# A change to a kernel

A Trainium2 kernel in Tile. Each change is traced through the code before it is run; then its result is given, and at the end why.

## The inputs

From the reference program:

~~~python
D_MODEL = 1024
BATCH = 1
SEQ = 512
DEPTH = 1
HEAD_DIM = 64
BLOCK = 128
EPS = 1e-6
NEG_INF = -1e30
SWA_Q_HEADS = 8
SWA_KV_HEADS = 2
SWA_WINDOW = 128
DIL_PATTERNS = ((128, 1), (512, 4), (2048, 16))
N_DIL = 3
DIL_HEADS = 4
SSM_GROUP = 16
SSM_GROUPS = 32
SSM_WIDTH = SSM_GROUP * SSM_GROUPS
SSM_STATE = 64
DT_MIN = 1e-3
DT_MAX = 1e-1
N_BRANCH = 3
FFN_DIM = 2816
CONV_WIDTH = 3
A_Q = SWA_Q_HEADS * HEAD_DIM
A_KV = SWA_KV_HEADS * HEAD_DIM
B_Q = N_DIL * DIL_HEADS * HEAD_DIM
B_KV = DIL_HEADS * HEAD_DIM
GATE_W = N_BRANCH * D_MODEL
IN_SPLITS = (A_Q, A_KV, A_KV, B_Q, B_KV, B_KV, SSM_WIDTH, GATE_W)
IN_WIDTH = A_Q + 2 * A_KV + B_Q + 2 * B_KV + SSM_WIDTH + GATE_W
kernel_name = "hybrid_swa_dilated_s5_gated_block"
~~~

The reference program's inputs, by name, type and shape:

~~~text
x: float32 [1, 512, 1024]
norm_mix: float32 [1, 1024]
w_in: float32 [1, 1024, 5632]
attn_sinks: float32 [1, 8]
ssm_lambda_re: float32 [1, 32, 64]
ssm_lambda_im: float32 [1, 32, 64]
ssm_log_dt: float32 [1, 32]
ssm_b_re: float32 [1, 32, 64, 16]
ssm_b_im: float32 [1, 32, 64, 16]
ssm_c_re: float32 [1, 32, 16, 64]
ssm_c_im: float32 [1, 32, 16, 64]
ssm_d: float32 [1, 512]
w_glu: float32 [1, 512, 512]
b_glu: float32 [1, 512]
w_branch_a: float32 [1, 512, 1024]
w_branch_b: float32 [1, 256, 1024]
w_branch_c: float32 [1, 512, 1024]
w_out: float32 [1, 1024, 1024]
norm_ffn: float32 [1, 1024]
w_up: float32 [1, 1024, 5632]
conv_w: float32 [1, 3, 5632]
conv_b: float32 [1, 5632]
w_down: float32 [1, 2816, 1024]
norm_final: float32 [1024]
~~~

## The kernel

This version passes the check below. Parts that the changes do not touch are left out, as marked.

~~~python
import math
from contextlib import ExitStack
import concourse.bass as bass
import concourse.tile as tile
from concourse import mybir
from concourse._compat import with_exitstack
from concourse.masks import make_identity
F32 = mybir.dt.float32
F32R = mybir.dt.float32r
I32 = mybir.dt.int32
AF = mybir.ActivationFunctionType
ALU = mybir.AluOpType
AX = mybir.AxisListType
NWARM = 32
AUX_FIRST = (7, 11, 15, 19, 33, 35)
T = 512
DM = 1024
KD = DM // 128
NT = T // 128
FF = 2816
NF = FF // 128
EPS = 1e-6
NEG = -1e30
SCALE = 0.125
C_QA, C_KA, C_VA, C_QD, C_KD, C_VD, C_U, C_G = 0, 512, 640, 768, 1536, 1792, 2048, 2560
# ... lines 26 to 32 left out
):
    nc = tc.nc
    V, S, G, PE, SY = nc.vector, nc.scalar, nc.gpsimd, nc.tensor, nc.sync
    ctx.enter_context(tc.manual_schedule())
    const = ctx.enter_context(tc.tile_pool(name="const", bufs=1))
    st = ctx.enter_context(tc.tile_pool(name="st", bufs=4))
    hp_ = ctx.enter_context(tc.tile_pool(name="hT", bufs=1))
    yp = ctx.enter_context(tc.tile_pool(name="y8k", bufs=3))
    sl = ctx.enter_context(tc.tile_pool(name="sl", bufs=46))
    dr = ctx.enter_context(tc.tile_pool(name="dr", bufs=2, space=bass.MemoryType.DRAM))
    psp = ctx.enter_context(tc.tile_pool(name="psp", bufs=2, space=bass.MemoryType.PSUM))
    PSB = {"mm": 2, "sc": 2, "pt": 2, "o": 2}
    def slot(shape, dt=F32, name="s"):
        return sl.tile(shape, dt, tag="s", name=name)
    def y8(shape, dt=F32, name="y"):
        return yp.tile(shape, dt, tag="y8", name=name)
    def bank(tag, shape=(128, 512), name=None):
        return psp.tile(list(shape), F32, tag=tag, bufs=PSB[tag], name=name or tag)
    def cst(shape, name, dt=F32):
        return const.tile(shape, dt, name=name)
    def copy_act(o, i, scale=None):
        if scale is None:
            S.activation(o, i, AF.Copy)
        else:
            S.activation(o, i, AF.Copy, scale=scale)
    class Chunk:
        def __init__(self, loads, pieces):
            self.loads, self.defs, self.p = loads, pieces, {}
            self.own = pieces[0][2] is not None
        def load(self):
            self.raw = st.tile([128, 2048], F32, tag="raw", bufs=2, name="raw")
            for dst, src in self.loads:
                SY.dma_start(dst(self.raw), src)
        def split(self, i, hi_eng=None, lo_eng=None):
            shape, pairs, mk = self.defs[i]
            hi, lo = (mk or piece)(shape, "whi"), (mk or piece)(shape, "wlo")
            for view, src in pairs:
                r = src(self.raw)
                if hi_eng is None:
                    copy_act(view(hi), r)
                else:
                    hi_eng.tensor_copy(view(hi), r)
                (lo_eng or V).tensor_tensor(view(lo), r, view(hi).bitcast(F32), op=ALU.subtract)
            self.p[i] = (hi, lo)
    def piece(shape, tag):
        return st.tile(shape, F32R, tag=tag, name=tag)
    def full(t):
        return t
    def cols(w, c0, nl=1):
        def v(r):
            return r[:, :].rearrange("p (k n) -> p k n", n=256)
        wv = w.rearrange("(k p) n -> p k n", p=128)
        n = KD // nl
        c = Chunk([(lambda r, i=i: v(r)[:, i * n:i * n + n, :], wv[:, i * n:i * n + n, c0:c0 + 256])
                   for i in range(nl)],
                  [([128, 4, 256], [(lambda t: t[:, :, :], lambda r, i=i: v(r)[:, 4 * i:4 * i + 4, :])], None)
                   for i in range(2)])
        c.get = lambda k, a: tuple(t[:, k % 4, a * 128:a * 128 + 128] for t in c.p[k // 4])
        return c
    def qcols(w, cc):
        def v(r):
            return r[:, :].rearrange("p (k g n) -> p k g n", g=2, n=128)
        def src(r, i, j):
            return v(r)[:, 4 * i:4 * i + 4].rearrange("p k g (j d) -> p k j g d", j=2)[:, :, j, :, :]
# ... lines 97 to 106 left out
    def rows(nk, n, loads):
        pc = 1024 // nk
        def v(r):
            return r[:, :].rearrange("p (k n) -> p k n", n=n)
        c = Chunk([(lambda r, d=d: d(v(r)), s) for d, s in loads],
                  [([128, nk, pc], [(lambda t: t[:, :, :], lambda r, i=i: v(r)[:, :, i * pc:(i + 1) * pc])], None)
                   for i in range(n // pc)])
        def get(k, a):
            o = a * 128 % pc
            return tuple(t[:, k, o:o + 128] for t in c.p[a * 128 // pc])
        c.get = get
        return c
    def krows(w, k0, nk, c0, mk=None):
        def v(r):
            return r[:, 0:nk * 512].rearrange("p (k n) -> p k n", n=512)
        c = Chunk([(v, w.rearrange("(k p) n -> p k n", p=128)[:, k0:k0 + nk, c0:c0 + 512])],
                  [([128, 2, 512], [(lambda t: t[:, :, :], lambda r, i=i: v(r)[:, 2 * i:2 * i + 2, :])], None)
                   for i in range(nk // 2)] if mk is None else
                  [([128, 1, 512], [(lambda t: t[:, :, :], lambda r, i=i: v(r)[:, i:i + 1, :])], mk)
                   for i in range(nk)])
        n = 2 if mk is None else 1
        c.get = lambda k: tuple(t[:, k % n, :] for t in c.p[k // n])
        return c
    class Sum:
        def __init__(self, k0, nk, col, row):
            self.k0, self.nk, self.col, self.row = k0, nk, col, row
            self.src = w_down[0].rearrange("(k h p) n -> p k h n", h=2, p=128)
            self.defs, self.p, self.own, self.plus = [1], {}, False, None
            self.raw, self.next, self.summed = None, None, False
        def block(self, col, row):
            return self.src[:, self.k0:self.k0 + self.nk, row, col * 512:col * 512 + 512]
        def load(self):
            self.raw = raw_tile(self.nk)
            SY.dma_start(self.raw, self.block(self.col, self.row))
            if self.acc:
                G.dma_start(self.raw, self.block(*self.acc), accum_op=ADD)
        def sum(self):
            if self.plus is not None and not self.acc and not self.summed:
                V.tensor_tensor(self.raw, self.raw, self.plus.raw, op=ADD)
            self.summed = True
        def split(self, i, hi_eng=None, lo_eng=None):
            r = self.raw
            self.sum()
            hi, lo = (piece([128, 2, 512], n)[:, 0:self.nk, :] for n in ("whi", "wlo"))
            copy_act(hi, r)
            if self.next is not None and self.next.raw is not None:
                self.next.sum()
            V.tensor_tensor(lo, r, hi.bitcast(F32), op=SUB)
            self.p[0] = (hi, lo)
        def get(self, k):
            return tuple(t[:, k, :] for t in self.p[0])
    def mm3(ps, w, xh, xl, first, last):
        wh, wl = w
        PE.matmul(ps, wh, xh, start=first, stop=False)
        PE.matmul(ps, wh, xl, start=False, stop=False)
        PE.matmul(ps, wl, xh, start=False, stop=last)
    def mm3m(ps, xh, xl, w, first, last):
        wh, wl = w
        PE.matmul(ps, xh, wh, start=first, stop=False)
        PE.matmul(ps, xh, wl, start=False, stop=False)
        PE.matmul(ps, xl, wh, start=False, stop=last)
    def tile_mm(ps, w, c, nk, act, o=slice(0, T)):
        for k in range(nk):
            xh, xl = act(k)
            mm3(ps[:, o], w.get(k, c), xh[:, o], xl[:, o], k == 0, k == nk - 1)
# ... lines 172 to 175 left out
    def add(chunk, fn):
        units.append((chunk, fn))
        return len(units) - 1
    def before(u, *fns):
        plan.setdefault(u, []).extend(fns)
# ... lines 181 to 190 left out
        def load_to(n):
            while state["loaded"] < min(n, len(order)):
                if isinstance(order[state["loaded"]], Sum) and rn[0] >= 4 and not RB:
                    return
                order[state["loaded"]].load()
                state["loaded"] += 1
# ... lines 197 to 234 left out
    def emit(fn):
        if deferring[0]:
            queue.append(fn)
        else:
            fn()
    def pump(n):
        for _ in range(min(n, len(queue))):
            queue.pop(0)()
    def ts(o, i, s1, op0, s2=None, op1=None):
        if op1 is None:
            emit(lambda: V.tensor_scalar(o, i, s1, None, op0=op0))
        else:
            emit(lambda: V.tensor_scalar(o, i, s1, s2, op0=op0, op1=op1))
        return o
    def stt(o, a, s, b, op0, op1):
        emit(lambda: V.scalar_tensor_tensor(o, a, s, b, op0=op0, op1=op1))
        return o
    def tt(o, a, b, op, eng=None):
        emit(lambda: (eng or V).tensor_tensor(o, a, b, op=op))
        return o
# ... lines 255 to 262 left out
    def load_x(t):
        SY.dma_start(xa[t // 2][:, t % 2, :], x[0, t * 128:(t + 1) * 128, :])
# ... lines 265 to 293 left out
    hT = [hp_.tile([128, KD, T], F32R, tag=n, name=n) for n in ("hTh", "hTl")]
    stat = cst([128, 32], "stat")
    def rstd_of(dst, ss):
        V.tensor_scalar(dst, ss, 1.0 / DM, EPS, op0=ALU.mult, op1=ALU.add)
        G.tensor_tensor(dst, dst, mhalf.to_broadcast(list(dst.shape)), op=ALU.pow)
# ... lines 299 to 315 left out
    def square1(t):
        junk = st.tile([128, DM], F32, tag="whi", name="junk")
        S.activation(junk, xa[t // 2][:, t % 2, :], AF.Square, accum_out=stat[:, t:t + 1])
    def rstd1(t):
        rstd_of(stat[:, 4 + t:5 + t], stat[:, t:t + 1])
    def scale1(t):
        xv, rs = xa[t // 2][:, t % 2, :], stat[:, 4 + t:5 + t]
        if t % 2 == 0:
            V.tensor_scalar(xv, xv, rs, None, op0=ALU.mult)
        else:
            copy_act(xv[:, 512:], xv[:, 512:], scale=rs)
            V.tensor_scalar(xv[:, :512], xv[:, :512], rs, None, op0=ALU.mult)
    def trans1(pair, hook=lambda: None):
        to_hT(pair, [lambda k, i=i: xa[pair][:, i, k * 128:(k + 1) * 128] for i in range(2)], vcol[:, 0:8], hT,
              ("pt", "sc", "pt", "sc"), hook)
    def h_act(k):
        return hT[0][:, k, :], hT[1][:, k, :]
# ... lines 333 to 335 left out
    def u_first(c):
        for a in range(2):
            ups[c, a] = bank("mm" if c == 0 else "o")
        kh = KD // 2
        for kind, ks in ((0, range(KD)), (2, range(kh)), (1, range(KD)), (2, range(kh, KD))):
            for a in range(2):
                for k in ks:
                    w, xa_ = cu[c].get(k, a)[kind // 2], h_act(k)[kind % 2]
                    PE.matmul(ups[c, a][:, P0_], w, xa_[:, P0_], start=kind == 0 and k == 0,
                              stop=kind == 2 and k == KD - 1)
    def u_second(c):
        if c == 0:
            uT[0] = y8([128, 4, T], name="uT")
        for a in range(2):
            tile_mm(ups[c, a], cu[c], a, KD, h_act, P1_)
            copy_act(uT[0][:, 2 * c + a, :], ups[c, a])
# ... lines 352 to 357 left out
    def masks_pool():
        G.memset(maskA, 0.0)
        G.memset(maskB, 0.0)
        for m_, strict in ((maskA, 1), (maskB, 0)):
            G.affine_select(out=m_[:, 128:256], in_=m_[:, 128:256], pattern=[[-1, 128]], base=0,
                            channel_multiplier=1, compare_op=ALU.is_ge, fill=NEG)
            G.affine_select(out=m_[:, 0:128], in_=m_[:, 0:128], pattern=[[1, 128]], base=-strict,
                            channel_multiplier=-1, compare_op=ALU.is_ge, fill=NEG)
    def masks_dve():
        V.tensor_reduce(mod4, ident[:, :].rearrange("p (a b) -> p b a", b=4), axis=AX.X, op=ALU.add)
        V.tensor_scalar(mod4, mod4, -1.0, -NEG, op0=ALU.add, op1=ALU.mult)
        V.tensor_tensor(mask2[:, :].rearrange("p (a b) -> p a b", b=4),
                        maskB[:, 128:256].rearrange("p (a b) -> p a b", b=4),
                        mod4[:, None, :].to_broadcast([128, 32, 4]), op=ALU.min)
        V.tensor_scalar(nsink, sink, -1.0, None, op0=ALU.mult)
        V.tensor_reduce(i32, ident[:, :].rearrange("p (b c) -> p c b", c=32), axis=AX.X, op=ALU.add)
    cnt = [0]
    def tiny(n=16, dt=F32):
        cnt[0] += 1
        return cst([128, n], f"t{cnt[0]}", dt)[:, :]
    MUL, ADD, SUB = ALU.mult, ALU.add, ALU.subtract
    MAGIC = 12582912.0
    ex = [tiny() for _ in range(4)]
    exi = tiny(dt=I32)
    def exact_exp(o, i):
        c, k, r, p = ex
        ts(c, i, -87.0, ALU.max, 88.0, ALU.min)
        ts(k, c, 1.0 / math.log(2.0), MUL, MAGIC, ADD)
        ts(k, k, MAGIC, SUB)
        stt(r, k, -0.693359375, c, MUL, ADD)
        stt(r, k, 2.12194440e-4, r, MUL, ADD)
        ts(p, r, 1.0 / 5040.0, MUL)
        for f in (720.0, 120.0, 24.0, 6.0, 2.0, 1.0):
            stt(p, p, 1.0 / f, r, ADD, MUL)
        ts(exi, k, 127.0, ADD, 8388608.0, MUL)
        return stt(o, p, 1.0, exi.bitcast(F32), ADD, MUL)
    def exact_sincos(sn, cs, th):
        k, r, r2, s = ex
        ts(k, th, 2.0 / math.pi, MUL, MAGIC, ADD)
        ts(k, k, MAGIC, SUB)
        stt(r, k, -1.5703125, th, MUL, ADD)
        stt(r, k, -4.837512969970703125e-4, r, MUL, ADD)
# ... lines 400 to 411 left out
        ts(f, f, MAGIC, ADD)
        ts(f, f, MAGIC, SUB)
        q = stt(tiny(), f, -4.0, k, MUL, ADD)
        e1, e2, e3 = (ts(tiny(), q, float(v), ALU.is_equal) for v in (1, 2, 3))
# ... lines 416 to 427 left out
    def cmul(o, a, b, t, eng=None):
        tt(t[0], a[0], b[0], MUL, eng)
        tt(t[1], a[1], b[1], MUL, eng)
        tt(t[2], a[0], b[1], MUL, eng)
        tt(t[3], a[1], b[0], MUL, eng)
        tt(o[0], t[0], t[1], SUB, eng)
        tt(o[1], t[2], t[3], ADD, eng)
    pcol = cst([128, 48], "pcol")
# ... lines 436 to 440 left out
    def bc(v):
        return v[:, :, None].to_broadcast([128, 16, 16])
    def ssm_cols():
        pp = bank("o")
        PE.transpose(pp[:, 0:48], prow, ident[0:48, 0:48])
        V.tensor_copy(pcol, pp[:, 0:48])
    def ssm_cols2():
        pp = bank("sc")
        PE.transpose(pp[:, 0:48], vrow2, ident[0:48, 0:48])
        V.tensor_copy(vcol2, pp[:, 0:48])
        V.tensor_scalar(bglu_h, vcol2[:, 8:12], 0.5, None, op0=ALU.mult)
    def ssm_scalars():
# ... lines 453 to 468 left out
        tmp2 = tt(tiny(), nr, li, MUL)
        tt(fi, fi, tmp2, SUB)
        tt(fi, fi, den, MUL)
        tt(mag4, mag, mag, MUL)
        tt(mag4, mag4, mag4, MUL)
        deferring[0] = False
    def ssm_phase():
        ct, sq = tiny(), tiny(32)
        def csq(a):
            o = tiny(32)
            tt(sq, a, a, MUL, G)
            tt(ct, a[:, 0:16], a[:, 16:32], MUL, G)
            tt(o[:, 0:16], sq[:, 0:16], sq[:, 16:32], SUB, G)
            tt(o[:, 16:32], ct, ct, ADD, G)
            return o
# ... lines 484 to 500 left out
    def ssm_b():
        deferring[0] = True
        W.append(y8([128, 2, 4, 16, 16], name="W"))
        wt.extend(slot([128, 2, 16, 16], name="wt") for _ in range(2))
        cmul([W[0][:, i, 3] for i in range(2)], [b[:, :, :] for b in braw], [bc(fr), bc(fi)],
             [t[:, i] for t in wt for i in range(2)])
        for tau in (2, 1, 0):
            cmul([W[0][:, i, tau] for i in range(2)], [W[0][:, i, tau + 1] for i in range(2)], [bc(ar), bc(ai)],
                 [t[:, i] for t in wt for i in range(2)])
        deferring[0] = False
    def ssm_c():
        v0 = slot([128, 2, 16, 16], name="V0")
        for i in range(2):
            pb = bank("pt")
            for a in range(4):
                PE.transpose(pb[:, a * 128:(a + 1) * 128], craw[i][:, a].rearrange("r d p -> r (d p)"), ident)
            pbv = pb[:, :].rearrange("p (q g h) -> p q g h", g=2, h=16)
            for g in range(2):
                copy_act(v0[64 * g:64 * g + 64, i], pbv[64 * g:64 * g + 64, :, g, :])
        V0.extend(v0[:, i] for i in range(2))
        DI.append(slot([128, 16, 32], name="DI"))
        tt(DI[0], i32[:, None, :].to_broadcast([128, 16, 32]), dcol[:, :, None].to_broadcast([128, 16, 32]), MUL)
        for i in range(2):
            for g in range(2):
                p = slice(64 * g, 64 * g + 64)
                copy_act(V0b[i][p, :, g, :], V0[i][p], scale=None if i == 0 else -1.0)
    def ssm_cpow():
        Vw.append(y8([128, 2, 4, 16, 16], name="Vw"))
        vt = [slot([128, 2, 16, 16], name="vt") for _ in range(2)]
        prev = V0
        for k in range(4):
            nxt = [Vw[0][:, i, k] for i in range(2)]
            cmul(nxt, prev, [bc(ar), bc(ai)], [t[:, i] for t in vt for i in range(2)], G)
            prev = nxt
            if k in (2, 3):
                yield
    INJ, OB, TZ, US, BDs = {}, {}, {}, {}, []
    def expand(dst, src, j, scale=None):
        for g in range(2):
            p = slice(64 * g, 64 * g + 64)
            copy_act(dst[p, :, :, g, :], src[p].rearrange("p k (t j) h -> p t k j h", j=4)[:, :, :, j, :], scale=scale)
    def ssm_bd(j):
        for i in range(2):
            expand(BDs[j % 2][i], W[0][:, i], j)
        US[j] = slot([128, 4, 128], name="us")
        for tau in range(4):
            V.tensor_copy(US[j][32 * tau:32 * tau + 32],
                          uT[0][32 * j:32 * j + 32].rearrange("p t (c a) -> p t c a", a=4)[:, :, :, tau])
    def ssm_inj(j):
        bd = BDs[j % 2]
        INJ[j] = [slot([128, 4, 128], name="inj") for _ in range(2)]
        for i in range(2):
            pb = bank("pt")
            for t in range(4):
                PE.transpose(pb[:, t * 128:(t + 1) * 128],
                             bd[i][:, t].rearrange("p k g h -> p (k g h)"), ident)
            copy_act(INJ[j][i][:, :, :], pb[:, :].rearrange("p (t c) -> p t c", t=4))
        pk = bank("o", (128, 4, 32))
        for t in range(4):
            for i in range(2):
                PE.matmul(pk[:, t, :], bd[i][:, t].rearrange("p k g h -> p (k g h)"),
                          V0b[i][:, 4 * t + j].rearrange("p g h -> p (g h)"), start=(i == 0), stop=(i == 1))
        tz = TZ[j]
        for ti in range(4):
            for to in range(ti + 1, 4):
                b = 3 - (to - ti)
                copy_act(tz[32 * ti:32 * ti + 32, :, to, :], pk[32 * b:32 * b + 32, :, :])
        for ti in range(4):
            tt(tz[32 * ti:32 * ti + 32, :, ti, :], pk[96:128, :, :],
               DI[0][96:128].rearrange("p (t j) c -> p t j c", j=4)[:, :, j, :], ADD)
    def ssm_ob(j):
        for i in range(2):
            expand(OB[j][i], Vw[0][:, i], j, None if i == 0 else -1.0)
    yS = []
    Es, Xs, A4s = {}, {}, {}
    def ssm_e(j):
        def v(tab):
            return tab.rearrange("p (t j) b -> p t j b", j=4)[:, :, j, :]
        b = [v(t)[:, :, None, :].to_broadcast([128, 4, 8, 16]) for t in eb]
        a = [v(t)[:, :, :, None].to_broadcast([128, 4, 8, 16]) for t in ea]
        E = [slot([128, 4, 8, 16], name="E") for _ in range(2)]
        t0 = slot([128, 4, 8, 16], name="et")
        tt(E[0], b[0], a[0], MUL, G)
        tt(t0, b[1], a[1], MUL, G)
        tt(E[0], E[0], t0, SUB, G)
        tt(E[1], b[0], a[1], MUL, G)
        tt(t0, b[1], a[0], MUL, G)
        tt(E[1], E[1], t0, ADD, G)
        Es[j] = [e[:, :, :, :].rearrange("p t a b -> p (t a b)") for e in E]
        A4s[j] = slot([128, 4, 128], name="a4")
        V.tensor_copy(A4s[j], mag4.rearrange("p (t j) -> p t j", j=4)[:, :, j:j + 1].to_broadcast([128, 4, 128]))
        V.memset(A4s[j][:, :, 0:1], 0.0)
    def ssm_m1(j):
# ... lines 594 to 606 left out
        tt(zr, zr, a, ADD, G)
        tt(zi, zi, b, SUB, G)
        a4 = A4s.pop(j)[:, :, :].rearrange("p t c -> p (t c)")
        V.tensor_tensor_scan(a, a4, zr, 0.0, op0=MUL, op1=ADD)
        V.tensor_tensor_scan(b, a4, zi, 0.0, op0=MUL, op1=ADD)
        yield
        X = [slot([128, 4, 128], name="X") for _ in range(2)]
        x3 = slot([128, 512], name="xt")[:, :]
        def sh(v):
            return v.rearrange("p (t c) -> p t c", c=128)[:, :, 0:127]
# ... lines 617 to 619 left out
        tt(x3, b, Ei, MUL)
        tt(X[0][:, :, 1:128], sh(zr), sh(x3), SUB, G)
        tt(zi, a, Ei, MUL)
        tt(b, b, Er, MUL)
# ... lines 624 to 626 left out
    def ssm_m2(j):
        if not yS:
            yS.append(y8([128, 4, T], name="yS"))
        X, tz, us, ob = Xs.pop(j), TZ.pop(j), US.pop(j), OB.pop(j)
        py = bank("o", (128, 4, 128))
        for t in range(4):
            PE.matmul(py[:, t, :], tz[:, t].rearrange("p a b -> p (a b)"), us[:, t, :], start=True, stop=False)
            for i in range(2):
                PE.matmul(py[:, t, :], ob[i][:, t].rearrange("p k g h -> p (k g h)"), X[i][:, t, :],
                          start=False, stop=(i == 1))
        for tau in range(4):
            o = yS[0][32 * j:32 * j + 32].rearrange("p t (c a) -> p t c a", a=4)[:, :, :, tau]
            copy_act(o, py[32 * tau:32 * tau + 32])
    def to_nat(src, name, strided=False):
        pb = bank("pt")
        v = src[:, :].rearrange("p (i r) -> p r i", r=4) if strided else src[:, :].rearrange("p (b i) -> p b i", b=4)
        for b in range(4):
            PE.transpose(pb[:, b * 128:(b + 1) * 128], v[:, b, :], ident)
        o = slot([128, 4, 128], name=name)
        copy_act(o, pb[:, :].rearrange("p (b c) -> p b c", b=4))
        return o
    proj = {}
    def proj_unit(chunk, a, key):
        def fn():
            ps = bank("mm")
            tile_mm(ps, chunk, a, KD, h_act)
            proj[key] = slot([128, T], name="pj")
            copy_act(proj[key], ps)
        return add(chunk, fn)
    ya = []
    VA = []
    def attn_a(i):
        nk = 1 if i == 0 else 2
        k0 = 0 if i == 0 else (i - 1) * 128
        mx, nm, l, es = (cst([128, 8], f"{n}{i}") for n in ("mxA", "nmA", "lA", "esA"))
        kA = proj["kA"]
        P = {}
        for jp in range(2):
            pb = [bank("sc", (128, 2, 256)) for _ in range(2)]
            for a in range(2):
                for g in range(2):
                    p = slice(64 * g, 64 * g + 64)
                    PE.matmul(pb[g][:, a, 0:nk * 128], proj["qA", 2 * jp + a][p, i * 128:i * 128 + 128],
                              kA[p, k0:k0 + nk * 128], start=True, stop=True)
            for g in range(2):
# ... lines 672 to 693 left out
        for kb in range(nk):
# ... lines 695 to 703 left out
            for g in range(2):
                PE.matmul(po[64 * g:64 * g + 64, :], VA[0][:, k0 // 128 + kb, 64 * g:64 * g + 64], pTs[g],
                          start=(kb == 0), stop=(kb == nk - 1), skip_group_check=True)
        pov = po[:, :].rearrange("p (j q) -> p j q", j=4)
        o = slice(i * 128, i * 128 + 128)
        copy_act(ya[0][:, :, o], pov)
        tt(ya[1][:, :, o], pov, ya[0][:, :, o].bitcast(F32), SUB)
        yield
    zh, zl, yc = {}, {}, []
    GC = math.sqrt(2.0 / math.pi)
    def gelu(t):
# ... lines 715 to 723 left out
        copy_act(zh[t], y)
        tt(zl[t], y, zh[t][:, :].bitcast(F32), SUB)
        yield
    def glu_unit(chunk, t):
        def fn():
            if not yc:
                yc.extend(y8([128, 4, T], F32R, name=f"yc{i}") for i in range(2))
            ps = bank("mm")
            tile_mm(ps, chunk, t, 4, lambda k: (zh[k], zl[k]))
            a = slot([128, T], name="gl")
            S.activation(a, ps, AF.Tanh, bias=bglu_h[:, t:t + 1], scale=0.25)
            stt(a, a, 1.0, yS[0][:, t, :], ADD, MUL)
            copy_act(yc[0][:, t, :], a, scale=0.25)
            stt(yc[1][:, t, :], a, 0.25, yc[0][:, t, :].bitcast(F32), MUL, SUB)
        return add(chunk, fn)
    yb = {}
    VB = {}
    def r4(v):
        return v.rearrange("p (i r) -> p r i", r=4)
    def attn_b(hp):
        mx, nm, l = (cst([128, 3, 4, 2], f"{n}{hp}") for n in ("mxB", "nmB", "lB"))
        kB = proj["kB", hp]
        P0 = {}
        for ip in range(2):
            pb = [bank("sc", (128, 2, 256)) for _ in range(2)]
            for a in range(2):
                i = 2 * ip + a
                nk, k0 = (1, 0) if i == 0 else (2, (i - 1) * 128)
                for e in range(2):
                    p = slice(64 * e, 64 * e + 64)
                    PE.matmul(pb[e][:, a, 0:nk * 128], proj["qB", 0, hp][p, i * 128:i * 128 + 128],
                              kB[p, k0:k0 + nk * 128], start=True, stop=True)
            for e in range(2):
# ... lines 757 to 775 left out
        d1 = dr.tile([T, 4], F32, tag="d1", name="d1")
        nlp = cst([128, 4, 2, 2], f"nlpB{hp}")
        SQ = G
# ... lines 779 to 784 left out
        for g in (1, 2):
            mk = maskB[:, 128:256] if g == 1 else mask2[:, :]
            pb = [bank("sc", (128, 4, 128)) for _ in range(2)]
            for r in range(4):
                for e in range(2):
                    p = slice(64 * e, 64 * e + 64)
                    PE.matmul(pb[e][:, r, :], r4(proj["qB", g, hp][p, :])[:, r, :], r4(kB[p, :])[:, r, :],
                              start=True, stop=True)
            for e in range(2):
# ... lines 794 to 812 left out
        ew = cst([128, 3, 8], f"ewB{hp}")
        tt(ew, mn[:, None, :].to_broadcast([128, 3, 8]), nf, SUB)
        S.activation(ew, ew, AF.Exp)
        tt(lf, lf, ew, MUL)
# ... lines 817 to 820 left out
        d2 = dr.tile([T, 2], F32, tag="d2", name="d2")
# ... lines 822 to 872 left out
        copy_act(yb[hp][0], po)
        tt(yb[hp][1], po, yb[hp][0][:, :].bitcast(F32), SUB)
        yield
    m, th = {}, {}
    def gate_unit(chunk, a, b, d):
        def fn():
            ps = bank("mm")
            tile_mm(ps, chunk, a, KD, h_act)
            t = slot([128, T], name="th")
            S.activation(t, ps, AF.Tanh, scale=0.5)
            if b == 0:
                m[d] = t
            else:
                th[b, d] = t
        return add(chunk, fn)
    def gate_chunks(b):
        return [cols(w_in[0], C_G + b * DM + c * 256) for c in range(4)]
# ... lines 890 to 906 left out
    def mix(d):
        mh[d], ml[d] = slot([128, T], F32R, name="mh"), slot([128, T], F32R, name="ml")
        copy_act(mh[d], m[d], scale=0.5)
        stt(ml[d], m[d], 0.5, mh[d][:, :].bitcast(F32), MUL, SUB)
    def branch_units(nk, loads, act, b):
        n = 2048 // nk
        us_ = []
        for c in range(DM // n):
            ch = rows(nk, n, loads(c * n, n))
            for a in range(n // 128):
                us_.append(branch_unit(ch, a, nk, act, b, c * (n // 128) + a))
        return us_
# ... lines 919 to 923 left out
    def h2_act(k):
        return h2[0][:, k, :], h2[1][:, k, :]
    def residual(t, half, ps, sq):
        o = slice(half * 512, half * 512 + 512)
        v = x1[t // 2][:, t % 2, o]
        tt(v, v, ps, ADD)
        S.activation(ps, v, AF.Square, accum_out=sq[:, half * 4 + t:half * 4 + t + 1])
    def rms(t, sq):
        r = sq[:, 8 + t:9 + t]
        tt(r, sq[:, t:t + 1], sq[:, 4 + t:5 + t], ADD)
        rstd_of(r, r)
        return r
    def out_unit(chunk, pair, half, ci, last):
        def fn():
            if not x1:
                x1.extend(y8([128, 2, DM], name=f"x1{i}") for i in range(2))
                for t in range(NT):
                    SY.dma_start(x1[t // 2][:, t % 2, :], x[0, t * 128:(t + 1) * 128, :])
            toks = (2 * pair, 2 * pair + 1)
            first = ci == (0 if half == 0 else 0)
            order = [(t, k) for k in range(4) for t in toks]
            if first:
                for t in toks:
                    acc[t] = bank(("sc", "o") [half] if pair == 0 else ("sc", "mm")[half], name="acc")
            if ci == 1:
                order = [(t, k) for t in toks for k in range(4)]
            for t, k in order:
                kk = ci * 4 + k
                o = slice(t * 128, t * 128 + 128)
                mm3m(acc[t], mh[kk][:, o], ml[kk][:, o], chunk.get(k), kk == 0, kk == KD - 1)
                if kk == KD - 1:
                    residual(t, half, acc[t], ssq)
                    if last:
                        r = rms(t, ssq)
                        xs[t] = [slot([128, 512], name="xs") for _ in range(2)]
                        for hf in range(2):
                            ts(xs[t][hf], x1[t // 2][:, t % 2, hf * 512:hf * 512 + 512], r, MUL)
        return fn
    def norm2(pair, tags):
        if not h2:
            h2.extend(hp_.tile([128, KD, T], F32R, tag=n, name=n + "2") for n in ("hTh", "hTl"))
        to_hT(pair, [lambda k, x_=xs[2 * pair + i]: x_[k // 4][:, k % 4 * 128:k % 4 * 128 + 128] for i in range(2)],
              vcol2[:, 0:8], h2, tags)
    cpar = cst([128, 4, NF * 2], "cpar")
    cws = []
    def conv_load():
        for i in range(2):
            cws.append(slot([88, 128], name="cw"))
            for a in range(2):
                k = 2 * i + a
                src = conv_w[0, k] if k < 3 else conv_b[0]
                SY.dma_start(cws[i][44 * a:44 * a + 44, :], src.rearrange("(k p) -> k p", p=128))
    def conv_params():
        for i in range(2):
            pb = bank("pt")
            PE.transpose(pb[:, 0:88], cws[i], ident[0:88, 0:88])
            V.tensor_copy(cpar[:, 2 * i:2 * i + 2, :].rearrange("p a k -> p (a k)"), pb[:, 0:88])
    def conv(dst, ps, f):
        S.activation(dst, ps, AF.Identity, bias=cpar[:, 3, f:f + 1], scale=cpar[:, 2, f:f + 1])
        stt(dst[:, 1:T], ps[:, 0:T - 1], cpar[:, 1, f:f + 1], dst[:, 1:T], MUL, ADD)
        stt(dst[:, 2:T], ps[:, 0:T - 2], cpar[:, 0, f:f + 1], dst[:, 2:T], MUL, ADD)
# ... lines 985 to 997 left out
        def product():
            tt(v, v, g, MUL)
            if a and c < NP - 1:
                later.append(lambda: sums(c))
        later.append(product)
    NP, FULL = NF // 2, 5
    H, R = {}, {}
    Q0, Q1 = slice(0, 256), slice(256, 512)
    other = {}
    def store(dt=F32R):
        if other.get(dt):
            return other[dt].pop(0)
        return slot([128, T], dt, name="op")[:, :]
    def parts(key, src, view=lambda t: t):
        h, l = store(), store()
        copy_act(view(h), src)
        tt(view(l), src, view(h).bitcast(F32), SUB)
        H[key] = (h, l)
    def sums(c):
# ... lines 1017 to 1024 left out
        s5 = s6 = a21
        tt(R[c - c % 2, 4][:, Q1 if c % 2 else Q0], a11, a21, SUB)
        tt(s5, a21, a22, SUB)
        parts((c, 1), v[:, 0, :])
        tt(s6, s5, a11, SUB)
        two = lambda t: t.rearrange("p (j n) -> p j n", j=2)
        if c < FULL:
# ... lines 1032 to 1038 left out
    def late(c, i):
        o = Q0 if (c, i) == (NP - 1, 4) else slice(0, T)
        parts((c, i), R.pop((c, i))[:, o], lambda t: t[:, o])
    TOK = {"p1": (1, 0), "p5": (1, 1), "p6": (2, 0), "p4": (2, 1), "p2": (3, 0), "p3": (3, 1)}
    def tok(c, kind):
        if kind == "p7":
            key, j = (c - c % 2, 4), c % 2
        else:
            i, j = TOK[kind]
            key = (c, i)
        return tuple(t[:, j * 256:j * 256 + 256] for t in H[key])
    def up_unit(chunk, c, a, val, o, tag):
        def fn():
            if o.start == 0:
                fps[c, a, val] = bank(tag, name="up")
            tile_mm(fps[c, a, val], chunk, a, KD, h2_act, o)
            if o.stop == T:
                up_use(c, a, val)
        return fn
    gfin, x2, RB, RW, rn = [], [], [], [], [0]
    xd = dr.tile([T, DM], F32, tag="xd", bufs=1, name="xd")
    def park():
        for t in range(NT):
            SY.dma_start(xd[t * 128:(t + 1) * 128, :], x1[t // 2][:, t % 2, :])
    def down_begin():
        x2.append(hp_.tile([128, NT, DM], F32, tag="hTh", name="x2"))
        big = hp_.tile([128, 4, DM], F32, tag="hTl", name="big")
        RB.extend(big[:, j, :] for j in range(4))
    def load_x2(t):
        SY.dma_start(x2[0][:, t, :], xd[t * 128:(t + 1) * 128, :])
    def load_gfin():
        gfin.append(y8([128, 2 * DM], name="gfin")[:, 0:DM])
        SY.dma_start(gfin[0], norm_final[None, :].to_broadcast([128, DM]))
    def raw_tile(nk):
        j = rn[0] % 8
        rn[0] += 1
        if j < 4 and len(RW) <= j // 2:
            RW.append(st.tile([128, 2048], F32, tag="raw", bufs=2, name="raw"))
        t = RW[j // 2][:, j % 2 * 1024:j % 2 * 1024 + 1024] if j < 4 else RB[j - 4]
        return t.rearrange("p (k n) -> p k n", n=512)[:, 0:nk, :]
    PS = {}
    BANK = {"p1": "sc", "p5": "pt", "p6": "mm", "p4": "o", "p2": "sc", "p7": "mm", "p3": "o"}
    def xv(t, half):
        return x2[0][:, t, half * 512:half * 512 + 512]
    def add_to(t, half, ps, op=ADD):
        tt(xv(t, half), xv(t, half), ps, op)
    def square(t, half, junk):
        S.activation(junk, xv(t, half), AF.Square, accum_out=fss[:, 2 * t + half:2 * t + half + 1])
    def down_unit(blocks, kind, first, last, ts_=(0, 1)):
        def fn():
            for t in ts_:
                if first:
                    PS[kind, t] = bank(BANK[kind], name=kind)
                todo = [(ch, k0, k) for ch, k0, n in blocks for k in range(n)]
                for i, (ch, k0, k) in enumerate(todo):
                    xh, xl = (v[:, t * 128:t * 128 + 128] for v in tok(k0 + k, kind))
                    mm3m(PS[kind, t], xh, xl, ch.get(k), first and i == 0, last and i == len(todo) - 1)
                if last:
                    ends(kind, t)
        return fn
    def ends(kind, t):
        ps = PS[kind, t]
        if kind == "p1":
            es[t] = slot([128, 512], name="e")
            copy_act(es[t], ps)
            add_to(t, 0, ps)
        elif kind == "p6":
            tt(es[t], es[t], ps, ADD)
            add_to(2 + t, 0, es[t])
        elif kind == "p4":
            e, p5 = es[t], PS["p5", t]
            add_to(2 + t, 0, ps)
            slow.extend((lambda: tt(e, p5, e, SUB), lambda: add_to(t, 1, e), lambda: add_to(2 + t, 1, e)))
        elif kind == "p2":
            add_to(t, 0, ps)
            square(t, 0, ps)
        elif kind == "p3":
            if t == 1:
                part(0, 1)
                power(0)
            add_to(t, 1, ps)
            square(t, 1, ps)
            ys[t] = slot([128, 512], name="y")
            tt(ys[t], xv(t, 1), gfin[0][:, 512:], MUL)
            if t == 1:
                given(0)
                part(1, 1)
                power(1)
                given(1)
    ys = {}
    def given(t):
        ms = fss[:, 8 + t:9 + t]
        ts(ys[t], ys[t], ms, MUL)
        SY.dma_start(out[0, t * 128:(t + 1) * 128, 512:], ys[t])
        copy_act(xv(t, 0), xv(t, 0), scale=ms)
        SY.dma_start(out[0, t * 128:(t + 1) * 128, 0:512], xv(t, 0))
    def last_tokens():
        for t in (2, 3):
            add_to(t, 0, PS["p7", t - 2])
            add_to(t, 1, PS["p7", t - 2], SUB)
            square(t, 0, PS["p7", t - 2])
            square(t, 1, PS["p7", t - 2])
    def last_powers():
        for t in (2, 3):
            part(t, 0)
            part(t, 1)
            power(t)
    def first_halves():
        for t in range(2):
            part(t, 0)
            tt(xv(t, 0), xv(t, 0), gfin[0][:, 0:512], MUL)
    def scaled(t, half):
        o = slice(half * 512, half * 512 + 512)
        stt(xv(t, half), xv(t, half), fss[:, 8 + t:9 + t], gfin[0][:, o], MUL, MUL)
        SY.dma_start(out[0, t * 128:(t + 1) * 128, o], xv(t, half))
    def power(t):
        ms = fss[:, 8 + t:9 + t]
        G.tensor_tensor(ms, ms, mhalf, op=ALU.pow)
    slow = []
    es = {}
    def part(t, half):
        ms, ss = fss[:, 8 + t:9 + t], fss[:, 2 * t + half:2 * t + half + 1]
        stt(ms, ss, 1.0 / DM, epsv if half == 0 else ms, MUL, ADD)
    for j in range(4):
        OB[j] = [slot([128, 4, 4, 2, 16], name="ob") for _ in range(2)]
        TZ[j] = slot([128, 4, 4, 32], name="tz")
        for t in OB[j]:
            V.memset(t, 0.0)
        S.activation(TZ[j][:, :, :, :].rearrange("p a b c -> p (a b c)"), epsv.to_broadcast([128, 512]), AF.Copy,
                     scale=0.0)
    wup = bank("o", name="wup")
    for i in range(NWARM):
        PE.transpose(wup[:, 0:128], ident, ident)
    masks_pool()
    for i in range(2):
        V0b.append(slot([128, 16, 2, 16], name="V0b"))
        G.memset(V0b[i], 0.0)
    for j in range(2):
        BDs.append([slot([128, 4, 4, 2, 16], name="bd") for _ in range(2)])
        for i in range(2):
# ... lines 1179 to 1215 left out
    proj_unit(ch, 0, "kA")
    proj_unit(ch, 1, "vA")
    for c, ch in enumerate(gate_chunks(0)):
        for a in range(2):
            gate_unit(ch, a, 0, 2 * c + a)
    for c0, key in ((C_KD, lambda a: ("kB", a)), (C_QD, lambda a: ("qB", 0, a)), (C_VD, lambda a: ("vB", a)),
                    (C_QD + 256, lambda a: ("qB", 1, a)), (C_QD + 512, lambda a: ("qB", 2, a))):
        ch = cols(w_in[0], c0)
        for a in range(2):
            proj_unit(ch, a, key(a))
    def loads_a(c0, n):
        v = w_branch_a[0].rearrange("(g j d) n -> g d j n", g=2, j=4)
        return [(lambda r, g=g: r[64 * g:64 * g + 64, :, :], v[g][:, :, c0:c0 + n]) for g in range(2)]
    branch_units(4, loads_a, lambda k: (ya[0][:, k, :], ya[1][:, k, :]), 0)
    for c, ch in enumerate(gate_chunks(1)):
        for a in range(2):
            gate_unit(ch, a, 1, 2 * c + a)
    gc = gate_chunks(2)
    for c, ch in enumerate(gc[:2]):
        for a in range(2):
            gate_unit(ch, a, 2, 2 * c + a)
    ch = rows(4, 512, [(lambda r: r, w_glu[0].rearrange("(k p) n -> p k n", p=128))])
    for t in range(4):
        glu_unit(ch, t)
    wb = w_branch_b[0].rearrange("(k p) n -> p k n", p=128)
    branch_units(2, lambda c0, n: [(lambda r: r, wb[:, :, c0:c0 + n])], lambda k: (yb[k][0], yb[k][1]), 1)
    for c, ch in enumerate(gc[2:]):
        for a in range(2):
            gate_unit(ch, a, 2, 4 + 2 * c + a)
    wc = w_branch_c[0].rearrange("(k p) n -> p k n", p=128)
    branch_units(4, lambda c0, n: [(lambda r: r, wc[:, :, c0:c0 + n])],
                 lambda k: (yc[0][:, k, :], yc[1][:, k, :]), 2)
    u_out = len(units)
    mk = lambda shape, tag: slot(shape, F32R, name="wo")
    ko = [krows(w_out[0], 4 * (i % 2), 4, 512 * (i // 2), mk if i < 2 else None) for i in range(4)]
    for pair, half, last in ((0, 0, False), (0, 1, True), (1, 1, False), (1, 0, True)):
        for ci in range(2):
            add(ko[2 * half + ci], out_unit(ko[2 * half + ci], pair, half, ci, last))
    for u, i, n in ((63, 0, 1), (64, 0, 2), (65, 0, 3), (66, 0, 4), (66, 1, 1), (67, 1, 2), (68, 1, 3), (69, 1, 4),
                    (69, 2, 1), (70, 2, 2), (71, 3, 1), (72, 3, 2)):
        early.setdefault(u, []).append((ko[i], n))
    u_up = len(units)
    for c in range(NF // 2):
        cg, cv = cols(w_up[0], c * 256), cols(w_up[0], FF + c * 256)
        for o in ((P0_, P1_) if c == 0 else (slice(0, T),)):
            for val, ch in enumerate((cg, cv)):
                for a in range(2):
                    add(ch, up_unit(ch, c, a, val, o, ("mm", "o")[val]))
    u_down = len(units)
    SWEEPS = ((("p1", 0, 0, None), ("p5", 1, 0, "p1"), ("p6", 1, 1, "p5"), ("p4", 0, 1, "p6")),
              (("p2", 0, 1, None), ("p7", 1, 0, "p3"), ("p3", 1, 1, None)))
    GROUPS = [(0, 2), (2, 2), (4, 2), (10, 1), (6, 2), (8, 2)]
    seq = [(kind, g) for g in GROUPS for kind in range(4)]
    seq2 = [(kind, g) for g in GROUPS[:-2] for kind in range(3)] + [(k, g) for k in (1, 0, 2) for g in GROUPS[-2:]]
    sums_ = []
    for sweep, order_ in zip(SWEEPS, (seq, seq2)):
        group = {}
        seen = []
        for i, (j, (k0, n)) in enumerate(order_):
            kind, col, row, plus = sweep[j]
            ch = group[kind, k0] = Sum(k0, n, col, row)
            ch.plus = group.get((plus, k0))
            ch.acc = {"p5": (0, 0), "p7": (1, 1)}.get(kind) if (kind, k0) != ("p5", 2) else None
            left = sum(sweep[q][0] == kind for q, _ in order_[i + 1:])
            blocks, tk = [(ch, k0, n)], (0, 1)
            if kind == "p3" and left < 2:
                if left:
                    pair = blocks
                else:
                    pair += blocks
                blocks, tk = pair, (1 - left,)
            u = add(ch, down_unit(blocks, kind, kind not in seen, left == 0 or len(tk) == 1, tk))
            seen.append(kind)
            sums_.append((u, ch))
    for u, c, i in ((7, 5, 2), (8, 0, 3), (9, 1, 3), (10, 10, 2), (11, 0, 4), (12, 6, 2), (13, 7, 2), (14, 2, 3),
                    (15, 3, 3), (16, 8, 2), (17, 9, 2), (18, 2, 4), (20, 4, 3), (24, 5, 3), (26, 4, 4), (28, 10, 3),
                    (29, 10, 4), (30, 6, 4), (31, 8, 4), (32, 6, 3), (33, 7, 3), (34, 8, 3), (35, 9, 3)):
        before(u_down + u, lambda c=c, i=i: late(c, i))
    before(u_down + 38, last_tokens)
    before(u_down + 39, last_powers)
    before(u_down + 40, first_halves, lambda: scaled(2, 0))
    before(u_down + 41, lambda: scaled(2, 1), lambda: scaled(3, 0), lambda: scaled(3, 1))
    for d in range(6):
        before(u_down + 25 + d, lambda: slow.pop(0)())
    for i, (u, ch) in enumerate(sums_):
        if i:
            sums_[i - 1][1].next = ch
        for d in (2, 3):
            if i + d < len(sums_):
                early.setdefault(u, []).append((sums_[i + d][1], 1))
    early.setdefault(u_down - 1, []).append((sums_[1][1], 1))
    def st_(g):
        return lambda: next(g)
    CP = ssm_cpow()
    A = [attn_a(i) for i in range(4)]
    B = [attn_b(i) for i in range(2)]
    M = [ssm_m1(j) for j in range(4)]
    before(0, lambda: pump(99), ssm_b, lambda: pump(6), ssm_phase)
    before(1, lambda: pump(9))
    before(2, lambda: pump(9))
    before(3, lambda: ssm_bd(0))
    before(4, lambda: ssm_inj(0), lambda: ssm_bd(1), lambda: ssm_e(0), st_(CP))
    before(5, lambda: ssm_inj(1), lambda: ssm_bd(2))
    before(6, lambda: ssm_inj(2), lambda: ssm_bd(3), st_(CP), st_(A[0]))
    before(7, st_(A[0]), lambda: ssm_inj(3))
    before(8, lambda: VA.append(to_nat(proj["vA"], "VA")), lambda: ssm_ob(0), lambda: ssm_ob(1))
    before(9, st_(A[0]), st_(M[0]), lambda: ssm_ob(2))
    before(10, lambda: ssm_ob(3), st_(A[0]), st_(M[0]), st_(A[1]))
    before(11, st_(A[1]))
    before(12, lambda: ssm_m2(0), lambda: ssm_e(1))
    before(13, st_(A[1]), st_(M[1]))
    before(14, st_(A[1]), st_(M[1]), st_(A[2]))
    before(15, st_(A[1]), st_(A[2]))
    before(16, lambda: ssm_m2(1), lambda: ssm_e(2))
    before(17, st_(A[2]), st_(M[2]))
    before(18, st_(A[2]), st_(M[2]), st_(A[3]))
    before(19, st_(A[2]), st_(A[3]))
    before(20, lambda: ssm_m2(2), lambda: VB.setdefault(0, [to_nat(proj["vB", 0], "VB0")]), lambda: ssm_e(3))
    before(21, st_(A[3]), st_(M[3]), lambda: VB[0].append(to_nat(proj["vB", 0], "VB1", True)))
    before(22, st_(A[3]), st_(M[3]), lambda: VB.setdefault(1, [to_nat(proj["vB", 1], "VB0")]))
    before(23, st_(A[3]), lambda: VB[1].append(to_nat(proj["vB", 1], "VB1", True)))
    before(24, lambda: ssm_m2(3))
    for u, h in ((25, 0), (26, 0), (28, 0), (30, 0), (31, 1), (32, 1), (33, 0), (34, 1), (35, 0), (36, 0), (36, 1),
                 (37, 0), (38, 0), (39, 1), (41, 1), (42, 1), (43, 1), (44, 1)):
        before(u, st_(B[h]))
    for t in range(4):
        g = gelu(t)
        for i in range(3):
            before(37 + t + i, st_(g))
    before(27, conv_load)
    before(30, conv_params)
    before(u_out + 2, lambda: S.activation(warm, mhalf, AF.Silu))
    before(u_out + 5, lambda: norm2(0, ("pt", "o", "pt", "o")))
    before(u_up + 2, lambda: norm2(1, ("pt", "sc", "pt", "sc")))
    before(u_up + 3, park)
    before(u_down, down_begin)
    before(u_down + 5, lambda: sums(NP - 1))
    before(u_down + 23, load_gfin)
    for t in range(NT):
        before(u_down + 8 + 2 * t, lambda t=t: load_x2(t))
    run(cu[1], 2)
_INS = ['x', 'norm_mix', 'w_in', 'attn_sinks', 'ssm_lambda_re', 'ssm_lambda_im', 'ssm_log_dt', 'ssm_b_re',
        'ssm_b_im', 'ssm_c_re', 'ssm_c_im', 'ssm_d', 'w_glu', 'b_glu', 'w_branch_a', 'w_branch_b', 'w_branch_c',
        'w_out', 'norm_ffn', 'w_up', 'conv_w', 'conv_b', 'w_down', 'norm_final']
_OUTS = [((1, 512, 1024), 'float32')]
def kernel(**inputs):
    import numpy as _np
    import concourse.bacc as _bacc
    import concourse.tile as _tile
    from concourse import mybir as _mybir
# ... lines 1366 to 1368 left out
    for name in _INS:
        a = _np.ascontiguousarray(inputs[name])
        arrays[f"in_{name}_dram"] = a
        args.append(nc.dram_tensor(f"in_{name}_dram", a.shape, _mybir.dt.from_np(a.dtype), kind="ExternalInput").ap())
    for i, (shape, dtype) in enumerate(_OUTS):
        dt = _mybir.dt.from_np(_np.dtype(dtype))
        args.append(nc.dram_tensor(f"out_{i}_dram", shape, dt, kind="ExternalOutput").ap())
# ... lines 1376 to 1380 left out
~~~

## The check

Each version is built for the chip and then run in the instruction-level simulator with its race detector on. The run must end, and the outputs must be finite and agree with the reference within bounds. A version can fail by a data race, a semaphore race, a deadlock, NaN or inf, wrong values, a read of memory that it has not written, or a refusal by the build. The simulator fills memory that was never written with NaN and refuses most reads of bytes that still belong to an earlier tile. Tile gives a tile its slot at its first write; tiles of one tag take their slots in the order in which the code first writes them, while other ready work may be reordered; a deadlock over slots is found when the kernel is built. The race detector takes semaphore waits and drains, with what follows from them, as order. Queue order serves between TensorE's matmuls and transposes, except in the row-tile case below; on another engine it does not order a compute instruction's write after an earlier compute instruction's read, whatever the distance. It also counts as data races, when nothing orders them, two engines on one PSUM bank and 32-partition quadrant, reads included; two matmuls from different row tiles of one tiling mode into one bank and quadrant; and two Pool instructions in which different Q7 cores both read or both write the same 16 partitions, the cores being counted from each operand's start partition. A wait on an engine's compute instruction covers its earlier compute instructions. Most reads of SBUF or PSUM bytes last written under another tensor's name are refused, padding included.

## Change 1, to the kernel above

~~~diff
--- before.py
+++ after.py
@@ -542,6 +542,7 @@
     def ssm_bd(j):
         for i in range(2):
             expand(BDs[j % 2][i], W[0][:, i], j)
+    def ssm_us(j):
         US[j] = slot([128, 4, 128], name="us")
         for tau in range(4):
             V.tensor_copy(US[j][32 * tau:32 * tau + 32],
@@ -1113,14 +1114,14 @@
             add_to(t, 0, ps)
             square(t, 0, ps)
         elif kind == "p3":
-            if t == 1:
-                part(0, 1)
-                power(0)
             add_to(t, 1, ps)
             square(t, 1, ps)
             ys[t] = slot([128, 512], name="y")
             tt(ys[t], xv(t, 1), gfin[0][:, 512:], MUL)
-            if t == 1:
+            if t == 0:
+                part(0, 1)
+                power(0)
+            else:
                 given(0)
                 part(1, 1)
                 power(1)
@@ -1132,17 +1133,15 @@
         SY.dma_start(out[0, t * 128:(t + 1) * 128, 512:], ys[t])
         copy_act(xv(t, 0), xv(t, 0), scale=ms)
         SY.dma_start(out[0, t * 128:(t + 1) * 128, 0:512], xv(t, 0))
-    def last_tokens():
-        for t in (2, 3):
-            add_to(t, 0, PS["p7", t - 2])
-            add_to(t, 1, PS["p7", t - 2], SUB)
-            square(t, 0, PS["p7", t - 2])
-            square(t, 1, PS["p7", t - 2])
-    def last_powers():
-        for t in (2, 3):
-            part(t, 0)
-            part(t, 1)
-            power(t)
+    def last_add(t, half):
+        add_to(t, half, PS["p7", t - 2], SUB if half else ADD)
+    def last_squares(t):
+        for half in range(2):
+            square(t, half, PS["p7", t - 2])
+    def last_power(t):
+        part(t, 0)
+        part(t, 1)
+        power(t)
     def first_halves():
         for t in range(2):
             part(t, 0)
@@ -1252,7 +1251,7 @@
         for ci in range(2):
             add(ko[2 * half + ci], out_unit(ko[2 * half + ci], pair, half, ci, last))
     for u, i, n in ((63, 0, 1), (64, 0, 2), (65, 0, 3), (66, 0, 4), (66, 1, 1), (67, 1, 2), (68, 1, 3), (69, 1, 4),
-                    (69, 2, 1), (70, 2, 2), (71, 3, 1), (72, 3, 2)):
+                    (69, 2, 1), (70, 2, 2), (70, 3, 2)):
         early.setdefault(u, []).append((ko[i], n))
     u_up = len(units)
     for c in range(NF // 2):
@@ -1266,7 +1265,7 @@
               (("p2", 0, 1, None), ("p7", 1, 0, "p3"), ("p3", 1, 1, None)))
     GROUPS = [(0, 2), (2, 2), (4, 2), (10, 1), (6, 2), (8, 2)]
     seq = [(kind, g) for g in GROUPS for kind in range(4)]
-    seq2 = [(kind, g) for g in GROUPS[:-2] for kind in range(3)] + [(k, g) for k in (1, 0, 2) for g in GROUPS[-2:]]
+    seq2 = [(kind, g) for g in GROUPS[:-3] for kind in range(3)] + [(k, g) for k in (1, 0, 2) for g in GROUPS[-3:]]
     sums_ = []
     for sweep, order_ in zip(SWEEPS, (seq, seq2)):
         group = {}
@@ -1291,10 +1290,12 @@
                     (15, 3, 3), (16, 8, 2), (17, 9, 2), (18, 2, 4), (20, 4, 3), (24, 5, 3), (26, 4, 4), (28, 10, 3),
                     (29, 10, 4), (30, 6, 4), (31, 8, 4), (32, 6, 3), (33, 7, 3), (34, 8, 3), (35, 9, 3)):
         before(u_down + u, lambda c=c, i=i: late(c, i))
-    before(u_down + 38, last_tokens)
-    before(u_down + 39, last_powers)
-    before(u_down + 40, first_halves, lambda: scaled(2, 0))
-    before(u_down + 41, lambda: scaled(2, 1), lambda: scaled(3, 0), lambda: scaled(3, 1))
+    for u, t in ((36, 2), (37, 3)):
+        before(u_down + u, lambda t=t: last_add(t, 0), lambda t=t: last_add(t, 1))
+        before(u_down + u + 1, lambda t=t: last_squares(t))
+        before(u_down + u + 2, lambda t=t: last_power(t))
+    before(u_down + 39, lambda: scaled(2, 0), lambda: scaled(2, 1))
+    before(u_down + 40, first_halves, lambda: scaled(3, 0), lambda: scaled(3, 1))
     for d in range(6):
         before(u_down + 25 + d, lambda: slow.pop(0)())
     for i, (u, ch) in enumerate(sums_):
@@ -1317,18 +1318,18 @@
     before(4, lambda: ssm_inj(0), lambda: ssm_bd(1), lambda: ssm_e(0), st_(CP))
     before(5, lambda: ssm_inj(1), lambda: ssm_bd(2))
     before(6, lambda: ssm_inj(2), lambda: ssm_bd(3), st_(CP), st_(A[0]))
-    before(7, st_(A[0]), lambda: ssm_inj(3))
-    before(8, lambda: VA.append(to_nat(proj["vA"], "VA")), lambda: ssm_ob(0), lambda: ssm_ob(1))
+    before(7, st_(A[0]), lambda: ssm_inj(3), lambda: ssm_us(0))
+    before(8, lambda: VA.append(to_nat(proj["vA"], "VA")), lambda: ssm_ob(0), lambda: ssm_ob(1), lambda: ssm_us(1))
     before(9, st_(A[0]), st_(M[0]), lambda: ssm_ob(2))
-    before(10, lambda: ssm_ob(3), st_(A[0]), st_(M[0]), st_(A[1]))
-    before(11, st_(A[1]))
+    before(10, lambda: ssm_ob(3), st_(A[0]), st_(A[1]), st_(M[0]), lambda: ssm_us(2))
+    before(11, st_(A[1]), lambda: ssm_us(3))
     before(12, lambda: ssm_m2(0), lambda: ssm_e(1))
     before(13, st_(A[1]), st_(M[1]))
-    before(14, st_(A[1]), st_(M[1]), st_(A[2]))
+    before(14, st_(A[1]), st_(A[2]), st_(M[1]))
     before(15, st_(A[1]), st_(A[2]))
     before(16, lambda: ssm_m2(1), lambda: ssm_e(2))
     before(17, st_(A[2]), st_(M[2]))
-    before(18, st_(A[2]), st_(M[2]), st_(A[3]))
+    before(18, st_(A[2]), st_(A[3]), st_(M[2]))
     before(19, st_(A[2]), st_(A[3]))
     before(20, lambda: ssm_m2(2), lambda: VB.setdefault(0, [to_nat(proj["vB", 0], "VB0")]), lambda: ssm_e(3))
     before(21, st_(A[3]), st_(M[3]), lambda: VB[0].append(to_nat(proj["vB", 0], "VB1", True)))
~~~

### Trace

1. The diff, in order.
   - `ssm_bd` loses its `US[j]` block, which becomes `ssm_us(j)`: one `s` slot, reading `uT[0]`.
   - `ends("p3")`: `part(0,1)` and `power(0)` move from the start of t=1 to the end of t=0, touching `fss` and `ys`.
   - `last_tokens`/`last_powers` become per-token `last_add`, `last_squares`, `last_power`: p7 banks (tag `mm`), `x2`, `fss`.
   - Early splits of `ko[3]` move: (71,3,1),(72,3,2) become (70,3,2); tags `whi`, `wlo`, `raw`.
   - `seq2` slices at -3 instead of -2.
   - The tail `before` hooks become 36 to 40.
   - The schedule adds `ssm_us` at 7, 8, 10, 11 and swaps A and M steps at 10, 14, 18.

2. `seq2` count. Before: 4 groups * 3 + 3*2 = 18. After: 3*3 + 3*3 = 18. With 24 units in sweep 1, down units remain 0 to 41. After the change: 24-26 are p2,p7,p3 of group 0; 27-29 group 2; 30-32 group 4; 33,34,35 are p7 of 10, 6, 8; 36,37,38 are p2; 39,40,41 are p3. So p7's `left == 0` falls at 35, p2's at 38. For p3, `left < 2` holds at 40 and 41. `pair = blocks` followed by `pair += blocks` mutates the list captured by unit 40, so t=0 runs groups 6 and 8 in unit 40 and t=1 runs both in 41. Group 10's p3 at 39 covers both tokens. Every (kind, group) occurs once, so the sums stay complete.

3. Is each operand part ready? The `late` table: p7 at 33 reads key (10,4), made at 29. At 34, (6,4), made at 30. At 35, (8,4), made at 31. p2 at 36 reads (10,3), made at 28. At 37, (6,3) and (7,3), made at 32 and 33. At 38, (8,3) and (9,3), made at 34 and 35. A middle case: p7 at 31 reads (4,4), made at 26. All precede their use.

4. Does the new order upset `Sum` loads? p7 has `acc = (1,1)`, so `load` fetches block (1,0) and adds (1,1) by `accum_op`; `sum()` skips because `self.acc` is set. `plus` for p7 is therefore irrelevant, and p3 need not be loaded beside it. `raw_tile` cycles eight persistent regions, and their reuse is an ordinary tracked dependency. The accumulating transfer rereads what the first one wrote. The Trainium skill's DMA page asks for the earlier DMA's semaphore before such an access; both name the same tile bytes, so the dependency is tracked. Nothing here depends on a kind's place in `seq2`.

5. Piece rotation: at unit i, `early` names i+2 and i+3, so up to four `whi` pieces live, equal to `bufs=4`. Units 40 and 41 both need pieces 40 and 41, and nothing follows. The pair sits at the same place as before, so this closes.

6. p7 tail. After 35 the two `mm` banks are complete. Hook 36: `last_add(2,0)`, `last_add(2,1)` read `PS["p7",0]`. Hook 37: `last_squares(2)` overwrites that bank as `junk`, then `last_add(3,*)` reads the other bank, `PS["p7",1]`. Hook 38: `last_power(2)`, then `last_squares(3)`. Hook 39: `last_power(3)`, then `scaled(2,0)`, `scaled(2,1)`.
   Could a square destroy a bank still to be read? Both adds of one token precede both squares in code order, and VectorE-read against ScalarE-write on one bank is a tracked cross-engine pair. The loops register t=2 before t=3, and the scaled hooks come later in the list. Defaults `t=t` bind correctly.

7. Are token 2 and 3 values final? p6 and p4 ended by 23. `slow` gets six entries at 23, popped at 25 to 30, including `add_to(2+t, 1, e)`. Those precede 36. `scaled(3,*)` at 40 follows `last_power(3)` at 39. Operation per half: `SUB if half else ADD`, as in the removed code.

8. Tokens 0 and 1. `first_halves` at 40 runs `part(t,0)` needing `square(t,0)`, emitted by p2's `ends` in unit 38. It then multiplies half 0 by `gfin`, after the square read it. In unit 40, `ends("p3",0)`: add, square(0,1), `ys`, product, then `part(0,1)` reads `ms` from `part(0,0)` and the fresh column, then `power(0)`. Unit 41's else branch: `given(0)`, then `part(1,1)` after `square(1,1)`, `power(1)`, `given(1)`. Each `fss` column is written before it is read. `power` uses Pool on SBUF columns only, legal. Closed.

9. `s` slots at the tail. At `late(9,3)` before 35, (10,3) is live under both orders; (10,4), (6,4) have been read earlier than formerly. `ys[0]` comes at the end of 40, when (10,3) was read at 39 and all p7 parts are done. No request there depends on a later release.

10. `US`. Writers: hooks 7, 8, 10, 11. Last readers: `ssm_m2(0..3)` at 12, 16, 20, 24. Each write covers all 128 partitions, 32*tau. `uT` lives longer, to 11 instead of 6. Does this block a `y8` slot (three)? `W` is last read by `ssm_bd(3)` at 6 and `Vw` by `ssm_ob(3)` at 10; the next printed `y8` writer is `yS` at 12, after `ssm_us(3)` at 11. Even if `yS` took `uT`'s slot, its release is earlier in the code.

11. The A/M swap. `ssm_m1` and `attn_a` are partly left out. A's step now precedes M's second step, so intermediates of M (E, zr, zi, a, b) stay live while A's first P tiles appear. A rough count at 14: OB 6, TZ 3, us 3, gates 8, q and k 5, INJ 4, VA 1, M 6, giving 36. Two P, perhaps two transposed tiles and X plus `xt` (3) give about 43 of 46. At 10, `us` has two live instead of four, which offsets. No overflow follows from the printed lines, although hidden tiles keep the margin unproven. A and M exchange no printed buffers, so values do not depend on the swap.

12. `ko[3]`. By count `u_out` is 69: 1+6+8+10+8+8+4+4+8+4+8. `ko[2]` is used at 71 and 73, `ko[3]` at 72 and 74. Two pieces each make four `whi` and four `wlo`, exactly the pool. Branch-c chunks ended at 68, and `ko[0]`, `ko[1]` keep pieces in `s` slots. `raw` (two) holds `ko[2]` and `ko[3]` once `ko[1]` is split by 69. `ko[3]` must be complete for unit 72 in any case, so live sets hardly grow. `run` and `split_to` are left out.

13. Weighing. The riskiest new access is the square's overwrite of a p7 bank, closed by both `last_add` calls one hook earlier. The riskiest count is the slot peak around hooks 10 to 18, not shown to overflow. No printed line yields a fault, so a pass is forecast, with a slot deadlock as the residual risk.

Verdict before the run: it passes the check (chance of passing: 84 in 100).

### Result

The version passed the check.

## Why change 1 passed

A near version deadlocked:

~~~text
DeadlockException: Deadlock detected!
Tile yS_1561 (needed by I-1575, InstActivation from kernel.py::55) is waiting for a slot of tag 'y8' of pool 'y8k' (bufs=3); all of that tag's slots are held by uT_558, ya0_1348, ya1_1349.
Tile raw_1690 (needed by I-1691, InstDMACopy from kernel.py::65) is waiting for a slot of tag 'raw' (without tag= or offset=, a tile's tag is its name) of pool 'st' (bufs=2); all of that tag's slots are held by raw_1422, raw_1559.
If the tiles on a line above must be live at the same time, raise bufs= for their tag or give some of them another tag.
  line 1372, in kernel: with _tile.TileContext(nc) as tc:
~~~

From that version to this one:

~~~diff
--- before.py
+++ after.py
@@ -1119,7 +1119,12 @@
             ys[t] = slot([128, 512], name="y")
             tt(ys[t], xv(t, 1), gfin[0][:, 512:], MUL)
-            part(t, 1)
-            power(t)
-            given(t)
+            if t == 0:
+                part(0, 1)
+                power(0)
+            else:
+                given(0)
+                part(1, 1)
+                power(1)
+                given(1)
     ys = {}
     def given(t):
@@ -1315,16 +1320,16 @@
     before(6, lambda: ssm_inj(2), lambda: ssm_bd(3), st_(CP), st_(A[0]))
     before(7, st_(A[0]), lambda: ssm_inj(3), lambda: ssm_us(0))
-    before(8, lambda: VA.append(to_nat(proj["vA"], "VA")), lambda: ssm_ob(0), lambda: ssm_ob(1))
+    before(8, lambda: VA.append(to_nat(proj["vA"], "VA")), lambda: ssm_ob(0), lambda: ssm_ob(1), lambda: ssm_us(1))
     before(9, st_(A[0]), st_(M[0]), lambda: ssm_ob(2))
-    before(10, lambda: ssm_ob(3), st_(A[0]), st_(A[1]), st_(M[0]))
-    before(11, st_(A[1]), lambda: ssm_us(1))
+    before(10, lambda: ssm_ob(3), st_(A[0]), st_(A[1]), st_(M[0]), lambda: ssm_us(2))
+    before(11, st_(A[1]), lambda: ssm_us(3))
     before(12, lambda: ssm_m2(0), lambda: ssm_e(1))
     before(13, st_(A[1]), st_(M[1]))
     before(14, st_(A[1]), st_(A[2]), st_(M[1]))
-    before(15, st_(A[1]), st_(A[2]), lambda: ssm_us(2))
+    before(15, st_(A[1]), st_(A[2]))
     before(16, lambda: ssm_m2(1), lambda: ssm_e(2))
     before(17, st_(A[2]), st_(M[2]))
     before(18, st_(A[2]), st_(A[3]), st_(M[2]))
-    before(19, st_(A[2]), st_(A[3]), lambda: ssm_us(3))
+    before(19, st_(A[2]), st_(A[3]))
     before(20, lambda: ssm_m2(2), lambda: VB.setdefault(0, [to_nat(proj["vB", 0], "VB0")]), lambda: ssm_e(3))
     before(21, st_(A[3]), st_(M[3]), lambda: VB[0].append(to_nat(proj["vB", 0], "VB1", True)))
~~~

The riskiest place is `uT`. Moving the `US` copies out of `ssm_bd` keeps `uT` live past its old last read, while tag `y8` has `bufs=3`. `W` is last read by `ssm_bd(3)` at hook 6 and `Vw` by `ssm_ob(3)` at hook 10. The message shows that `ya0` and `ya1` hold the other two slots, so `yS`, first written in `ssm_m2(0)` at hook 12, needs `uT`'s slot. `before(11, st_(A[1]), lambda: ssm_us(3))` puts the last read of `uT` before that write.

The near version has `ssm_us(2)` at hook 15 and `ssm_us(3)` at hook 19. There I-1575, an activation (the `copy_act` into `yS`), waits for a slot held by `uT_558`, `ya0_1348` and `ya1_1349`. The release needs VectorE copies written after it, likely behind work that needs the stalled ScalarE. The `raw_1690` line is likely a consequence of that stall.

The deciding rule is a slot taken at first write and freed only after the tile's last access, here `uT`'s last read; the check's text gives the first half, and the message shows the slots still held. The tail changes keep their reads after their writes: both `last_add` calls of a token precede its squares.

On a chip. No chip run of this version is shown, and a pass in the simulator leaves that open.

The trace in hindsight. The forecast was right. Step 10 decided it: "Even if `yS` took `uT`'s slot, its release is earlier in the code" is exactly the protection. One statement there is false: "the next printed `y8` writer is `yS` at 12". The message puts `ya0_1348` and `ya1_1349` in `y8`, taken before I-1575; the printed `copy_act(ya[0][:, :, o], pov)` writes `ya`, and hook 10 is the last printed step of `A[0]`. So `yS` did need `uT`'s slot. The creation of `ya` is left out, so its tag was not visible.

The counts in steps 2, 3 and 12 hold on recount (42 down units, `u_out` 69). Step 11's 43 of 46 rested on left-out lines; the result settles its slot doubt and step 12's doubt about `run`.

To carry over. When a change delays the last read of a tile in a full pool tag, find the next first write that needs its slot and check that every delayed read is written before it.
